# A change to a kernel

A Trainium2 kernel in raw Bass. Each change is traced through the code before it is run; then its result is given, and at the end why.

## The inputs

From the reference program:

~~~python
D_MODEL = 1024
BATCH = 1
SEQ = 256
DEPTH = 1
CHUNK = 64
Q_BLOCK = 128
SB_HEADS = 8
SB_HEAD_DIM = 64
SB_WIDTH = SB_HEADS * SB_HEAD_DIM
RW_HEADS = 8
RW_HEAD_DIM = 64
RW_WIDTH = RW_HEADS * RW_HEAD_DIM
W_LORA = 64
A_LORA = 64
G_LORA = 128
GN_EPS = RW_HEAD_DIM * 1e-5
N_BRANCH = 2
SB_COLS = 3 * SB_WIDTH
RW_COLS = 3 * RW_WIDTH + W_LORA + A_LORA + G_LORA
GATE_COLS = N_BRANCH * D_MODEL
IN_COLS = SB_COLS + RW_COLS + GATE_COLS
D_FF = ((8 * D_MODEL + 3 * 256 - 1) // (3 * 256)) * 256
RMS_EPS = 1e-6
MEM_LEN = 256
ATT_WIDTH = D_MODEL // 2
HEAD_DIM = 64
N_ATT_HEADS = ATT_WIDTH // HEAD_DIM
CONV_WIDTH = D_MODEL - ATT_WIDTH
CONV_K = 3
DILATED_PATTERNS = ((128, 1), (512, 4), (2048, 16))
N_MEM_HEADS = 4
MEM_HEAD_DIM = D_MODEL // N_MEM_HEADS
D_FF_2 = 4 * D_MODEL
NORM_EPS = 1e-6
NEG_INF = -1e30
IN_COLS_2 = 3 * ATT_WIDTH + 3 * CONV_WIDTH
_drawn_inputs = setup_inputs
def setup_inputs(seed=0):
    out = dict(first_inputs(seed))
    for name, value in second_inputs(seed + 1).items():
        if name != "x":
            out[name + "_2"] = value
    return out
def setup_inputs(seed=0):
    import zlib
    import numpy as np
    out = dict(_drawn_inputs(seed))
    spreads = {}
    factors = {'lnx_b': 4.558,
     'g_mix_2': 6.088,
     'g_attn_out_2': 8.0,
     'g_conv_out_2': 8.0,
     'g_xattn_2': 8.0,
     'g_mem_2': 8.0,
     'g_mlp_2': 7.439,
     'g_final_2': 2.725}
    for name, (base, spread) in spreads.items():
        noise = np.random.default_rng([zlib.crc32(name.encode()), seed]).standard_normal(out[name].shape)
        drawn = base * np.exp(spread * noise) if base else spread * noise
        out[name] = __import__('jax').numpy.asarray(drawn.astype(out[name].dtype))
    for name, factor in factors.items():
        out[name] = (out[name] * factor).astype(out[name].dtype)
    return out
~~~

## The kernel

This version passes the check below. Parts that the changes do not touch are left out, as marked.

~~~python
import concourse.bass as bass
from concourse import mybir
from contextlib import ExitStack
import numpy as np
P = 128
SEQ = 256
NT = SEQ // P
D = 1024
KD = D // P
HW = 512
NPAIR = HW // P
HD = 64
NH = HW // HD
CHUNK = 64
# ... lines 15 to 20 left out
MEM_HEADS = 4
RING = 3
# ... lines 23 to 39 left out
        at = sum(x.shape[1] for x in parts[kind])
# ... lines 41 to 70 left out
def block_kernel(nc, A, out, dbg=None):
# ... lines 72 to 79 left out
    with ctx:
        def at(name, kb, shape, dt=f32):
            return nc.alloc_sbuf_tensor_at(name, shape, dt, offset=BASE + int(kb * KB))
        sems = {}
        def sem(name):
            if name not in sems:
                sems[name] = ctx.enter_context(nc.semaphore(name))
            return sems[name]
# ... lines 88 to 99 left out
        W = 109
# ... lines 101 to 154 left out
        mh = at("mh", A0, [P, KD, SEQ], f32r)
        ml = at("ml", A0 + 8, [P, KD, SEQ], f32r)
        gmix = at("gmix", W + 38, [P, D])
        gffn = at("gffn", W + 42, [P, D])
        gfin = at("gfin", W + 46, [P, D])
        tmp = at("tmp", W + 16, [P, NT, D])
        junk = at("junk", W + 54, [P, D])
        dg_ = at("dg", W + 24, [P, NT, P])
        dg = {n: dg_ for n in ("n1", "n2", "n3", "n4", "n5")}
# ... lines 164 to 177 left out
        m2h = at("m2h", W + 28, [P, KD, SEQ], f32r)
        m2l = at("m2l", W + 36, [P, KD, SEQ], f32r)
        dz = at("dz", W + 50, [P, 2, 384])
        dp = at("dp", W + 53, [P, 2, 384])
        dq = at("dq", W + 56, [P, 2, 384])
        km = at("km", W + 59, [P, KD, SEQ])
        crs = at("crs", W + 67, [P, SEQ])
        ars = at("ars", W + 68, [P, SEQ])
        memhl = at("memhl", W + 71, [P, KD, 2, SEQ], f32r)
        memh, meml = memhl[:, :, 0], memhl[:, :, 1]
# ... lines 188 to 195 stand in the diff
        HALVES = ("p1", "p2", "fin")
        TURNED = ("n1", "mem", "n2", "n3", "n4", "n5")
        LATER = ("n1", "mem", "n2", "n3", "n4", "n5")
        EVENTS = {"sq": {n: 2 * NT if n in HALVES else NT for n in ORDER},
                  "sd": {n: 1 if n in LATER else NT for n in ORDER},
                  "x": {n: 2 * NT for n in ("n2", "n3", "n4", "n5", "fin")},
# ... lines 202 to 205 left out
        for n in ("T", "hi", "xT"):
            EVENTS[n] = {n: KD for n in TURNED}
# ... lines 208 to 211 left out
        PS = ctx.enter_context(nc.psum_tensor("PS", [P, 8 * 512], f32))
        def bank(b):
            return PS[:, b * 512:(b + 1) * 512]
        HALVED = {"qk": 4, "gate": 8, "km": 2, "qk2": 3, "fill": 16, "qm": 6}
# ... lines 216 to 229 left out
        def col(i, n=1):
            return small[:, i:i + n]
        EPS, GEPS = 0, 1
        NORM = {n: 2 + 6 * i for i, n in enumerate(["n1", "p1", "n2", "p2", "n3", "mem", "att", "n4", "n5", "fin"])}
        DMX, DL, DRL = 62, 78, 94
        SQ2 = 126
        MMX, MSUM = 110, 118
# ... lines 237 to 244 left out
        def rows_unit(w, k0, k, c0=0, n=D):
            units.append((lambda s: w[bass.ds(k0 * P + s, k * P), c0:c0 + n].rearrange("(k p) n -> p k n", p=P), n))
# ... lines 247 to 271 left out
        U_O2 = [rows_unit(A["w_out_2"], k, 2) for k in O2_TILE]
        U_QM = [cols_unit(A["w_q_mem_2"], 256 * c) for c in range(4)]
        U_OM = [rows_unit(A["w_o_mem_2"], 2 * i, 2) for i in range(4)]
# ... lines 275 to 304 left out
        def first(f):
# ... lines 306 to 362 left out
        def _(pe):
            def mm(o, l, r, start, stop, **kw):
                return nc.tensor.matmul(o, l, r, start=start, stop=stop, **kw)
# ... lines 366 to 372 left out
            def by_feature(u, hi, lo, b, st=None, between=None, later=0, amidst=None):
# ... lines 374 to 376 left out
                if st and u not in EARLY:
                    for k in range(kt):
                        pe.wait_ge(norm_sem(st, "hi"), nth(st, "hi", k + 1))
                        for f in range(n // P):
                            o = PS[:, b * 512 + f * SEQ:b * 512 + (f + 1) * SEQ]
                            fs = slice(f * P, (f + 1) * P)
                            mm(o, wh[:, k, fs], hi[:, k, :], k == 0 and f == 0, False, skip_group_check=True)
                            mm(o, wl[:, k, fs], hi[:, k, :], False, False, skip_group_check=True)
                        if between and k == 0:
                            between(k)
# ... lines 387 to 392 left out
                if u in EARLY:
                    w = EARLY[u]
                    for part in range(UNIT // w):
                        ks = range(part * w // n, (part + 1) * w // n)
                        if between:
                            between(part)
# ... lines 399 to 419 left out
                for f in range(n // P):
                    o = PS[:, b * 512 + f * SEQ:b * 512 + (f + 1) * SEQ]
                    for k in range(kt):
                        if amidst:
                            amidst(f, k)
                        fs = slice(f * P, (f + 1) * P)
                        mm(o, wh[:, k, fs], hi[:, k, :], k == 0, False)
                        mm(o, wh[:, k, fs], lo[:, k, :], False, False)
                        last = mm(o, wl[:, k, fs], hi[:, k, :], False, k == kt - 1)
                    if between and f < n // P - 1:
                        between(f)
                last.then_inc(sem("units_used"), 1)
            def by_feature_wide(u, both, banks, later=0, before=None, between=None, amidst=None, first=None):
                n = units[u][1]
                wh, wl = split(u, n, later)
                for f in range(2):
                    if before:
                        before(f)
                    fs = slice(f * P, (f + 1) * P)
                    o = bank(banks[f])
                    for k in range(KD):
                        if amidst:
                            amidst(f, k)
                        mm(o, wh[:, k, fs], both[:, k].rearrange("p a t -> p (a t)"), k == 0, False, skip_group_check=True)
                    for k in range(KD):
                        last = mm(o[:, 0:SEQ], wl[:, k, fs], both[:, k, 0], False, k == KD - 1, skip_group_check=True)
                    if f == 0:
                        if first:
                            last.then_inc(sem(first), 1)
# ... lines 449 to 455 stand in the diff
                nc_ = n // 512
                if end:
                    steps = [(k, t, c) for t in range(NT) for c in range(nc_) for k in range(kt)]
                else:
                    steps = [(k, t, c) for k in range(kt) for t in range(NT) for c in range(nc_)]
                for k, t, c in steps:
# ... lines 462 to 467 stand in the diff
                    if end and k == kt - 1 and (t, c) != (NT - 1, nc_ - 1):
                        last.then_inc(sem("part_done"), 1)
                        if between:
                            between(t, c)
                last.then_inc(sem("units_used"), 1)
# ... lines 473 to 478 left out
            def transpose_in(st, src, b, ready):
                for t in range(NT):
                    for f in range(KD):
# ... lines 482 to 486 left out
            def keys_around(st, u):
                def amidst(f, k):
                    if f == 1 and k in (0, 6):
                        for g in range(KD):
# ... lines 491 to 494 left out
            def early_rows(st):
                def between(t, c):
                    if (t, c) == (1, 0):
                        row_ready(st, 0, 0)
                        for g in (0, 1, 2, 3):
                            turn_in(st, xres, 0, g, alone)
                        row_ready(st, 0, 1)
                        for g in (4, 5, 6, 7):
                            turn_in(st, xres, 0, g, alone)
                return between
# ... lines 505 to 512 left out
            def scale_row(st, b):
                pe.wait_ge(norm_sem(st, "dg"), nth(st, "dg", 1))
                sts = ("mem", "n2") if st == "n2" else (st,)
                for n, s_ in enumerate(sts):
# ... lines 517 to 525 left out
            def first_rows(c):
                pe.wait_ge(sem(f"x_loaded{c}"), 16)
                for g in range(4 * c, 4 * c + 4):
                    for t in range(NT):
                        turn_in("n1", xres, t, g, first)
# ... lines 531 to 599 left out
            def pairs(l, r, done, b=2, crossed=False):
                for tt in range(NT):
                    for j in range(NPAIR):
                        for c in range(2):
                            ts = slice(tt * P + c * CHUNK, tt * P + (c + 1) * CHUNK)
# ... lines 605 to 720 left out
            for p_ in range(NPAIR):
# ... lines 722 to 730 left out
                last.then_inc(sem("logits"), 1)
# ... lines 732 to 752 left out
                last.then_inc(sem("pair_values"), 1)
# ... lines 754 to 864 left out
            for i, u in enumerate(U_O):
                pe.wait_ge(sem("merged"), i // 2 + 1)
                by_token(u, mh, ml, 2 * i, 4, i == 0, i == 3)
# ... lines 868 to 870 left out
            pe.wait_ge(norm_sem("mem", "xT"), nth("mem", "xT", KD))
            keys_around("n2", U_KM[0])
            def ffn(i, n=0):
                later = FF_STEP * n
                if i < FF_CHUNKS:
# ... lines 876 to 879 left out
                    else:
                        if i == 1:
                            pe.wait_ge(sem("summed"), halved("km", 1))
# ... lines 883 to 888 left out
                if i:
                    pe.wait_ge(sem("ff_h"), i + FF_BODY * n)
                    by_token(U_F["d", i - 1], fh[(i - 1) % 2], fl[(i - 1) % 2], 0, 4, i == 1, i == FF_CHUNKS, later)
# ... lines 892 to 899 left out
            for i, u in enumerate(U_QK2):
# ... lines 901 to 906 left out
                elif i == 3:
                    pe.wait_ge(sem("summed"), halved("km", 2))
                by_feature_wide(u, xhl, QK2_BANKS[i])
            pe.wait_ge(sem("summed"), halved("qk2", 1))
            by_token(U_V2[0], xh, xl, 0, 2, True, False)
            def dilated_logits(p_):
# ... lines 913 to 915 left out
                    pe.wait_ge(sem("logits_read"), NPAIR + p_)
                for e in range(2):
                    mm(PS[:, (4 + e) * 512:(4 + e) * 512 + P], q2[half(e), p_, 0:P], k2[half(e), p_, 0:P], True, True)
                for e in range(2):
# ... lines 920 to 935 stand in the diff
                for e in range(2):
                    last = mm(PS[half(e), o + P:o + SEQ], v2[:, 1, head(2 * p_ + e)], dq[:, e, SEQ:384], False, True, skip_group_check=True)
                last.then_inc(sem("pair_values"), 1)
            def dilated_fill(i):
                if i == 0:
                    pe.wait_ge(sem("summed"), halved("qk2", 3))
                by_feature_wide(FILL2[i], xhl if i < 6 else memhl, (0, 1), first="first_tile",
# ... lines 943 to 949 left out
            by_token(U_V2[1], xh, xl, 4, 2, False, True)
# ... lines 951 to 958 left out
            by_token(U_VM[0], memh, meml, 0, VM_BANKS, True, False)
            sum_rows(lambda j: an[:, j, :], 1, 2)
            by_token(U_VM[1], memh, meml, 2, VM_BANKS, False, False)
            by_token(U_VM[2], memh, meml, 4, VM_BANKS, False, False)
            sum_rows(lambda j: cv[:, 1, j, :], 2, 3)
            by_token(U_VM[3], memh, meml, 6, VM_BANKS, False, True)
            for i, u in enumerate(U_O2):
                pe.wait_ge(sem("half_xT"), NPAIR if i < 2 else 2 * NPAIR)
                if i == 0:
                    pe.wait_ge(sem("vm_ready"), 2)
                    pe.wait_ge(sem("c_sd"), 2)
                if i == 3:
                    pe.wait_ge(sem("vm_ready"), 4)
                by_token(u, m2h, m2l, O2_TILE[i], 0, i == 0, i == 3, 0, early_rows("n4") if i == 3 else None)
            late_rows("n4")
            def queries(i):
                by_feature_wide(U_QM[i], xhl, (0, 1), first="first_tile",
                                before=(lambda f: pe.wait_ge(sem("summed"), halved("qm", 2 * i - 3 + f))) if i > 1 else None)
            for i in range(2):
                if i == 0:
                    by_feature(U_QM[i], xh, xl, 2, "n4", lambda k: last_rows("n4"))
                    scale_row("n4", 3)
# ... lines 981 to 1017 stand in the diff
            logits(1)
# ... lines 1019 to 1034 stand in the diff
                if i < FF2_CHUNKS:
                    if i >= 2:
                        pe.wait_ge(sem("mlp_out"), i - 1 + FF2_BODY * n)
                    if i == 0:
                        by_feature(U_M["u", i], xh, xl, 2, "n5", lambda k: last_rows("n5"))
                        scale_row("n5", 3)
                    else:
                        by_feature_wide(U_M["u", i], xhl, MLP_BANKS[i % 2], later)
                if i:
                    pe.wait_ge(sem("mlp_h"), i + FF2_BODY * n)
                    by_token(U_M["d", i - 1], fh[(i - 1) % 2], fl[(i - 1) % 2], 0, 4, i == 1, i == FF2_CHUNKS, later)
# ... lines 1046 to 1068 left out
        def _(act):
            chain = [0]
            def A_(o, i, f, **kw):
                return nc.scalar.activation(o, i, f, **kw)
# ... lines 1073 to 1076 left out
            def second_halves(dst, banks):
                return A_(dst, tiles(banks)[:, :, 1], ACT.Copy)
            def hi(u, n=0, step=0):
                if u >= NU:
                    return
                act.wait_ge(raw_loaded[u % RING], 16 * (u // RING + 1) + 16 * (step // RING) * n)
                if u >= RING:
                    act.wait_ge(sem("units_used"), u - RING + 1 + step * n)
                A_(whi[u % RING][:], raw[u % RING][:], ACT.Copy).then_inc(sem("hi_done"), 1)
# ... lines 1086 to 1093 left out
            def deviation_halves(st, src, ready):
                c = NORM[st]
                for t in range(NT):
                    ready(t, 0)
                    A_(junk[:, 0:512], src(t, 0), ACT.Square, accum_out=col(c + t)).then_inc(norm_sem(st, "sq"), 1)
# ... lines 1099 to 1101 left out
                    A_(junk[:, 512:D], src(t, 1), ACT.Square, accum_out=col(c + 4 + t)).then_inc(norm_sem(st, "sq"), 1)
                    act.wait_ge(norm_sem(st, "sq"), nth(st, "sq", 2 * t + 2))
                    A_(col(c + 2 + t), col(c + 4 + t), ACT.Sqrt, scale=1.0 / D, bias=col(SQ2 + t)).then_inc(norm_sem(st, "sd"), 1)
            def squares(st, src, t):
                if t:
                    act.wait_ge(norm_sem(st, "sq"), nth(st, "sq", t))
                A_(junk[:], src, ACT.Square, accum_out=col(NORM[st] + t)).then_inc(norm_sem(st, "sq"), 1)
            def root(st):
                c = NORM[st]
                act.wait_ge(norm_sem(st, "sq"), nth(st, "sq", NT))
                A_(col(c + 2, NT), col(c, NT), ACT.Sqrt, scale=1.0 / D, bias=col(EPS)).then_inc(norm_sem(st, "sd"), 1)
            def row_out(st, dst, b, n=SEQ):
                act.wait_ge(norm_sem(st, "row"), nth(st, "row", 1))
                A_(dst, PS[:, b * 512:b * 512 + n], ACT.Copy).then_inc(norm_sem(st, "rs"), 1)
# ... lines 1116 to 1120 left out
                        .then_inc(norm_sem(st, "hi"), 1)
# ... lines 1122 to 1190 left out
            for t in range(NT):
                A_(sv[:, t, :], bank(2 + t), ACT.Copy, scale=col(NORM["n1"] + 4 + t)).then_inc(sem("sv_ready"), 1)
# ... lines 1193 to 1199 left out
            def values_tile(tt):
                act.wait_ge(sem("tok_T"), 2 + tt)
                A_(vt_[:, tt, :], bank(7), ACT.Copy).then_inc(sem("tok_ready"), 1)
# ... lines 1203 to 1210 left out
            for p_ in range(NPAIR):
                act.wait_ge(sem("logits"), p_ + 1)
# ... lines 1213 to 1222 left out
                A_(lfh[:], st2[:], ACT.Copy).then_inc(sem("sb_hi"), 1)
# ... lines 1224 to 1234 left out
                if p_:
                    act.wait_ge(sem("pair_values"), p_)
# ... lines 1237 to 1249 left out
            act.wait_ge(sem("pair_values"), NPAIR)
            for j in range(2):
                A_(sboh[:, 2 * j:2 * j + 2, :], bank(6 + j).rearrange("p (f t) -> p f t", f=2), ACT.Copy).then_inc(sem("sbo_hi"), 1)
# ... lines 1253 to 1259 left out
            def y_round(tt):
                act.wait_ge(sem("y_done"), tt + 1)
                A_(rwoh[:, :, tt * P:(tt + 1) * P], yc[:, :, tt * P:(tt + 1) * P], ACT.Copy).then_inc(sem("rwo_hi"), 1)
# ... lines 1263 to 1282 left out
            for i, u in enumerate(U_RO):
                act.wait_ge(sem("merge_sum"), i + 1)
                A_(mh[:, 4 * i:4 * i + 4, :], gates[:, 4 * i:4 * i + 4, :], ACT.Copy).then_inc(sem("merged_hi"), 1)
# ... lines 1286 to 1296 left out
            def post(st, base, u, b):
                deviation_halves(st, lambda t, c: bank(b + 2 * t + c), lambda t, c: part_ready(base, u, t, c))
            def pre(st, g, place, last_of, filler=0):
                act.wait_ge(norm_sem(st, "x"), nth(st, "x", 2))
                squares(st, xres[:, 0, :], 0)
                round_T(st, g, xh, 0, range(KD), place, last_of)
# ... lines 1303 to 1307 left out
                if filler:
                    act.wait_ge(sem("units_used"), U_KM[filler - 1] + 1)
                    second_halves(km[:, 2 * filler - 2:2 * filler, :], KM_BANKS).then_inc(sem("second"), 1)
# ... lines 1311 to 1314 left out
            def ffn(i, n=0):
# ... lines 1316 to 1335 left out
                A_(fh[i % 2][:].rearrange("p f t -> p (f t)"), fb[i % 2][:], ACT.Copy).then_inc(sem("ff_hi"), 1)
# ... lines 1337 to 1351 left out
            for i in range(1, 4):
                act.wait_ge(sem("units_used"), U_QK2[i] + 1)
                second_halves((q2, k2)[i // 2][:, 2 * (i % 2):2 * (i % 2) + 2, :], QK2_BANKS[i]).then_inc(sem("second"), 1)
                hi(U_QK2[i] + RING)
# ... lines 1356 to 1362 stand in the diff
                                  accum_out=col(DL + 4 * p_ + 2 * t + e))
                last.then_inc(sem("pair_weights"), 1)
            def fill_tile(i, f):
                return cv[:, i // 2, 2 * (i % 2) + f, :] if i < 6 else km[:, 2 * (i - 4) + f, :]
            def fill_second(i):
                for f in range(2):
# ... lines 1369 to 1372 left out
                    A_(fill_tile(i, f), bank(f)[:, SEQ:], ACT.Copy).then_inc(sem("second"), 1)
            dilated_exp(0)
            after(U_V2[1])
            for t in range(NT):
                A_(v2[:, t, :], bank(2 + t), ACT.Copy, scale=col(NORM["n3"] + 4 + t)).then_inc(sem("v2_ready"), 1)
# ... lines 1378 to 1391 stand in the diff
            def row_root(dst, n, b):
                act.wait_ge(sem("c_ss"), n)
                A_(dst[:], PS[:, b * 512:b * 512 + SEQ], ACT.Sqrt, scale=1.0 / HW, bias=col(EPS)).then_inc(sem("c_sd"), 1)
            def half_round(n, src):
                for j in range(NPAIR):
                    act.wait_ge(sem("half_n"), NPAIR * n + j + 1)
                    A_(m2h[:, NPAIR * n + j, :], src[:, j, :], ACT.Copy).then_inc(sem("half_hi"), 1)
            act.wait_ge(sem("pair_values"), NPAIR + NPAIR)
# ... lines 1400 to 1407 left out
            def values_evac(t):
                for c in range(2):
                    part_ready(PART_VM, U_VM[3], t, c)
                    A_(vm[:, t, c * 512:(c + 1) * 512], bank(VM_BANKS[2 * t + c]), ACT.Copy, scale=col(NORM["mem"] + 4 + t)) \
                        .then_inc(sem("vm_ready"), 1)
            values_evac(0)
            half_round(1, cv[:, 0])
            values_evac(1)
# ... lines 1416 to 1441 stand in the diff
            nc.scalar.preload_act_table_set("exp_and_others")
            def queries_second(i):
                for f in range(2):
                    if f:
                        act.wait_ge(sem("units_used"), U_QM[i] + 1)
# ... lines 1447 to 1468 stand in the diff
            for u in U_OM[:3]:
                hi(u + RING)
            pre("n5", "g_mlp_2", alone, alone_last)
            hi(U_OM[3] + RING)
            row_out("n5", rs, 3)
# ... lines 1474 to 1499 left out
            A_(xn[:, 1, 0:512], xn[:, 1, 0:512], ACT.Copy, scale=col(NORM["fin"] + 5)).then_inc(sem("result_act"), 1)
# ... lines 1501 to 1504 left out
        def _(dve):
# ... lines 1506 to 1511 left out
            def lo(u, n=0, step=0):
                if u >= NU:
                    return
                dve.wait_ge(sem("hi_done"), u + 1 + step * n)
                V.tensor_tensor(wlo[u % RING][:], raw[u % RING][:], whi[u % RING][:].bitcast(f32), ALU.subtract) \
                    .then_inc(sem("unit_split"), 1)
            def summed(dst, banks):
                return V.tensor_tensor(dst, tiles(banks)[:, :, 0], dst, ALU.add)
            def inverse(st):
                c = NORM[st]
                dve.wait_ge(norm_sem(st, "sd"), nth(st, "sd", 1))
                link(V.reciprocal(col(c + 4, NT), col(c + 2, NT)))
                for t in range(NT):
                    last = V.tensor_scalar(dg[st][:, t, :], C("ident"), col(c + 4 + t), None, ALU.mult)
# ... lines 1526 to 1528 left out
            def two(b):
                return bank(b).rearrange("p (f t) -> p f t", f=2)
            def rest_T(st, g, hi_, lo_, f0, fs, place, last_of):
                for f in fs:
                    dve.wait_ge(norm_sem(st, "hi"), nth(st, "hi", last_of(f) + 1))
                    b, c = place(f)
                    V.scalar_tensor_tensor(out=lo_[:, f0 + f, :], in0=PS[:, b * 512 + c * SEQ:b * 512 + (c + 1) * SEQ],
                                           scalar=par_col(g, f), in1=hi_[:, f0 + f, :].bitcast(f32),
                                           op0=ALU.mult, op1=ALU.subtract).then_inc(norm_sem(st, "xT"), 1)
            V.memset(col(EPS), 1e-6)
            V.memset(col(GEPS), HD * 1e-5).then_inc(sem("eps_set"), 1)
# ... lines 1540 to 1560 left out
            for i, u in enumerate(U_RW):
# ... lines 1562 to 1581 left out
                if i == 4:
# ... lines 1583 to 1587 left out
                    V.tensor_tensor(sg[:], cs[:], sg[:], ALU.subtract).then_inc(sem("cs"), 1)
# ... lines 1589 to 1672 left out
            def gate_unit(i):
# ... lines 1674 to 1681 left out
                if i % 2 == 0:
                    dve.wait_ge(sem("sb_hi"), i // 2 + 1)
                    dve.wait_ge(sem("sb_masked"), i // 2 + 1)
                    V.tensor_tensor(lfl[:], st2[:], lfh[:].bitcast(f32), ALU.subtract).then_inc(sem("sb_lf"), 1)
# ... lines 1686 to 1745 left out
            def y_rest(tt):
                dve.wait_ge(sem("rwo_hi"), tt + 1)
                t = slice(tt * P, (tt + 1) * P)
                V.tensor_tensor(rwol[:, :, t], yc[:, :, t], rwoh[:, :, t].bitcast(f32), ALU.subtract).then_inc(sem("rwo"), 1)
# ... lines 1750 to 1752 left out
            for j in range(2):
                dve.wait_ge(sem("sbo_hi"), j + 1)
                V.tensor_tensor(sbol[:, 2 * j:2 * j + 2, :], bank(6 + j).rearrange("p (f t) -> p f t", f=2),
                                sboh[:, 2 * j:2 * j + 2, :].bitcast(f32), ALU.subtract).then_inc(sem("sb_evac"), 2)
# ... lines 1757 to 1780 left out
            for i, u in enumerate(U_RO):
# ... lines 1782 to 1785 left out
                V.tensor_tensor(ml[:, 4 * i:4 * i + 4, :], gates[:, 4 * i:4 * i + 4, :], mh[:, 4 * i:4 * i + 4, :].bitcast(f32),
                                ALU.subtract).then_inc(sem("merged"), 1)
# ... lines 1788 to 1798 left out
            def post(st, gain, loaded, b, then):
# ... lines 1800 to 1802 left out
                for t in range(NT):
                    for c in range(2):
                        h = slice(512 * c, 512 * c + 512)
                        dve.wait_ge(norm_sem(st, "sq"), nth(st, "sq", 2 * t + c + 1))
                        V.tensor_tensor(tmp[:, t, h], bank(b + 2 * t + c), gain[:, h], ALU.mult).then_inc(norm_sem(st, "y"), 1)
# ... lines 1808 to 1821 left out
            def residual(base, u, b, then):
                for t in range(NT):
                    for c in range(2):
                        h = slice(512 * c, 512 * c + 512)
                        part_ready(base, u, t, c)
                        V.tensor_tensor(xres[:, t, h], xres[:, t, h], bank(b + 2 * t + c), ALU.add).then_inc(norm_sem(then, "x"), 1)
                        if then != "fin" and (t, c) in ((0, 1), (1, 0)):
                            lo_piece(u - 1 + RING, 512 * t, 512 * t + 512)
            def key_sum(j):
                dve.wait_ge(sem("second"), halved("km", j + 1))
                summed(km[:, 2 * j:2 * j + 2, :], KM_BANKS).then_inc(sem("summed"), 1)
# ... lines 1833 to 1852 left out
            def key_scale(j):
                dve.wait_ge(sem("summed"), halved("km", j + 1))
                link(V.tensor_tensor(km[:, 2 * j:2 * j + 2, :], km[:, 2 * j:2 * j + 2, :], spread(rs_mem), ALU.mult))
            dve.wait_ge(norm_sem("n2", "rs"), nth("n2", "rs", 1))
            def ffn(i, n=0):
# ... lines 1858 to 1879 left out
                V.tensor_tensor(fl[i % 2][:].rearrange("p f t -> p (f t)"), fb[i % 2][:],
                                fh[i % 2][:].rearrange("p f t -> p (f t)").bitcast(f32), ALU.subtract).then_inc(sem("ff_h"), 1)
# ... lines 1882 to 1895 left out
            for i, u in enumerate(U_QK2):
# ... lines 1897 to 1906 left out
            def fill_evac(i, f):
                dst = cv[:, i // 2, 2 * (i % 2) + f, :] if i < 6 else km[:, 2 * (i - 4) + f, :]
                dve.wait_ge(sem("second"), halved("fill", 2 * i + f + 1))
                V.tensor_tensor(dst, bank(f)[:, 0:SEQ], dst, ALU.add).then_inc(sem("summed"), 1)
# ... lines 1911 to 1914 left out
            def dilated_max(p_):
                z = PS[:, 4 * 512:6 * 512].rearrange("p (e n) -> p e n", e=2)[:, :, 0:384]
                dve.wait_ge(sem("logits"), NPAIR + p_ + 1)
                if p_:
                    dve.wait_ge(sem("pair_weights"), NPAIR + p_)
                V.scalar_tensor_tensor(out=dz[:], in0=z, scalar=HD ** -0.5, in1=C("dil").unsqueeze(1).broadcast_to([P, 2, 384]),
                                       op0=ALU.mult, op1=ALU.add).then_inc(sem("logits_read"), 1)
# ... lines 1922 to 1935 stand in the diff
            for p_ in range(NPAIR):
                if p_:
                    dilated_max(p_)
                    dilated_weights(p_)
                fill_evac(2 * p_, 0)
# ... lines 1941 to 1965 left out
            def half_rest(n, src):
                for j in range(NPAIR):
                    dve.wait_ge(sem("half_hi"), NPAIR * n + j + 1)
                    V.tensor_tensor(m2l[:, NPAIR * n + j, :], src[:, j, :], m2h[:, NPAIR * n + j, :].bitcast(f32), ALU.subtract) \
# ... lines 1970 to 1974 left out
            lo(U_VM[0] + RING)
            half_rest(0, an)
            lo(U_VM[1] + RING)
            half_norm(1, crs, "g_conv_out_2", lambda j: cv[:, 0, j, :], cv[:, 0])
# ... lines 1979 to 1986 stand in the diff
                if i == 0:
                    dve.wait_ge(sem("units_used"), U_QM[i] + 1)
                    V.tensor_tensor(qm[:, 0:2, :], two(2), spread(rs), ALU.mult).then_inc(sem("qm_evac"), 1)
                    return
                for f in range(2):
                    dst = qm[:, 2 * i + f, :]
                    dve.wait_ge(sem("second"), halved("qm", 2 * i + f - 1))
                    V.tensor_tensor(dst, bank(f)[:, 0:SEQ], dst, ALU.add).then_inc(sem("summed"), 1)
                    dve.wait_ge(sem("summed"), halved("qm", 2 * i + f - 1))
                    last = V.tensor_tensor(dst, dst, rs, ALU.mult)
# ... lines 1997 to 2034 stand in the diff
                lo(u + RING)
            residual(PART_OM, U_OM[3], 0, "n5")
            pre("n5", "g_mlp_2", alone, alone_last, U_OM[3])
            dve.wait_ge(norm_sem("n5", "rs"), nth("n5", "rs", 1))
            def mlp(i, n=0):
# ... lines 2040 to 2055 left out
                V.tensor_tensor(fl[i % 2][:].rearrange("p f t -> p (f t)"), fb[i % 2][:],
                                fh[i % 2][:].rearrange("p f t -> p (f t)").bitcast(f32), ALU.subtract).then_inc(sem("mlp_h"), 1)
# ... lines 2058 to 2070 left out
            for t in range(NT):
                dve.wait_ge(norm_sem("fin", "sd"), nth("fin", "sd", t + 1))
                last = V.reciprocal(col(c + 4 + t), col(c + 2 + t))
# ... lines 2074 to 2078 left out
                for h in (slice(0, 512), slice(512, D))[t:]:
                    V.scalar_tensor_tensor(out=xn[:, t, h], in0=xres[:, t, h], scalar=col(c + 4 + t), in1=gfin[:, h],
# ... lines 2081 to 2084 left out
def kernel(**inputs):
# ... lines 2086 to 2095 left out
    for name, a in given.items():
        arrays[f"in_{name}_dram"] = a
        A[name] = nc.dram_tensor(f"in_{name}_dram", a.shape, _mybir.dt.from_np(a.dtype), kind="ExternalInput").ap()
# ... lines 2099 to 2102 left out
~~~

## The check

Each version is built for the chip and then run in the instruction-level simulator with its race detector on. The run must end, and the outputs must be finite and agree with the reference within bounds. A version can fail by a data race, a semaphore race, a deadlock, NaN or inf, wrong values, a read of memory that it has not written, or a refusal by the build. The simulator fills memory that was never written with NaN and refuses most reads of bytes that still belong to an earlier tile.

## Change 1, to the kernel above

~~~diff
--- before.py
+++ after.py
@@ -188,8 +188,15 @@
         mem = at("mem", W + 87, [P, NT, D])
         vm = at("vm", W + 87, [P, NT, D])
         qm = at("qm", W, [P, KD, SEQ])
+        kmh = at("kmh", W + 79, [P, KD, SEQ], f32r)
+        kml = at("kml", W + 59, [P, KD, SEQ], f32r)
+        vmh = at("vmh", W + 71, [P, NT, D], f32r)
+        vml = at("vml", W + 87, [P, NT, D], f32r)
+        qmh = at("qmh", W + 28, [P, KD, SEQ], f32r)
+        qml = at("qml", W + 36, [P, KD, SEQ], f32r)
+        mql = [at(f"mql{i}", W + 52 + 2 * i, [P, NT, SEQ], f32r) for i in range(2)]
         mp = [at(f"mp{i}", W + 8 + 4 * i, [P, NT, SEQ]) for i in range(2)]
-        mq = [at(f"mq{i}", W + 10 + 4 * i, [P, NT, SEQ]) for i in range(2)]
+        mqh = [at(f"mqh{i}", W + 10 + 4 * i, [P, NT, SEQ], f32r) for i in range(2)]
         omh = at("omh", W + 16, [P, KD, SEQ], f32r)
         oml = at("oml", W + 24, [P, KD, SEQ], f32r)
         ORDER = ["n1", "mem", "p1", "n2", "p2", "n3", "n4", "n5", "fin"]
@@ -449,7 +456,7 @@
                         if between:
                             between()
                 last.then_inc(sem("units_used"), 1)
-            def by_token(u, hi, lo, k0, b, first, end, later=0, between=None):
+            def by_token(u, hi, lo, k0, b, first, end, later=0, between=None, second_tile=None):
                 n = units[u][1]
                 kt = UNIT // n
                 wh, wl = split(u, n, later)
@@ -462,6 +469,8 @@
                     ts = slice(t * P, (t + 1) * P)
                     o = bank(b[t * nc_ + c] if isinstance(b, tuple) else b + t * nc_ + c)
                     ns = slice(c * 512, (c + 1) * 512)
+                    if second_tile and t == 1 and k == 0 and c == 0:
+                        second_tile()
                     mm(o, hi[:, k0 + k, ts], wh[:, k, ns], first and k == 0, False)
                     mm(o, hi[:, k0 + k, ts], wl[:, k, ns], False, False)
                     last = mm(o, lo[:, k0 + k, ts], wh[:, k, ns], False, end and k == kt - 1)
@@ -920,16 +929,16 @@
                     last = mm(PS[:, (4 + e) * 512 + P:(4 + e) * 512 + 384], q2[half(e), p_, P:SEQ], k2[half(e), p_, :], True, True)
                 last.then_inc(sem("logits"), 1)
             def dilated_turn(p_):
-                pe.wait_ge(sem("d_w"), p_ + 1)
+                pe.wait_ge(sem("weights_scaled"), p_ + 1)
                 if p_ == 0:
                     pe.wait_ge(sem("v2_ready"), 2)
                 for e in range(2):
                     for c in range(3):
                         o = (2 + e) * 512 + c * P
                         last = nc.tensor.transpose(PS[:, o:o + P], dp[:, e, c * P:(c + 1) * P], C("ident"))
-                last.then_inc(sem("d_T"), 1)
+                last.then_inc(sem("weights_T"), 1)
             def dilated_values(p_):
-                pe.wait_ge(sem("d_q"), p_ + 1)
+                pe.wait_ge(sem("weights_out"), p_ + 1)
                 o = (6 + p_ // 2) * 512 + p_ % 2 * SEQ
                 for e in range(2):
                     mm(PS[half(e), o:o + SEQ], v2[:, 0, head(2 * p_ + e)], dq[:, e, 0:SEQ], True, False, skip_group_check=True)
@@ -981,37 +990,44 @@
                 else:
                     queries(i)
             def logits(h):
-                pe.wait_ge(sem("qm_evac"), h + 1)
+                pe.wait_ge(sem("qm_split"), h + 1)
+                if h == 0:
+                    pe.wait_ge(sem("kv_split"), 2)
                 if h >= 2:
                     pe.wait_ge(sem("m_exp"), 2 * (h - 1))
                 for t in range(NT):
+                    o = PS[:, (2 + h % 2) * 512 + t * SEQ:(2 + h % 2) * 512 + (t + 1) * SEQ]
+                    ts = slice(t * P, (t + 1) * P)
                     for e in range(2):
-                        last = mm(PS[:, (2 + h % 2) * 512 + t * SEQ:(2 + h % 2) * 512 + (t + 1) * SEQ],
-                                  qm[:, 2 * h + e, t * P:(t + 1) * P], km[:, 2 * h + e, :], e == 0, e == 1)
-                last.then_inc(sem("m_z"), 1)
+                        mm(o, qmh[:, 2 * h + e, ts], kmh[:, 2 * h + e, :], e == 0, False)
+                        mm(o, qmh[:, 2 * h + e, ts], kml[:, 2 * h + e, :], False, False)
+                        last = mm(o, qml[:, 2 * h + e, ts], kmh[:, 2 * h + e, :], False, e == 1)
+                last.then_inc(sem("logits"), 1)
             def weights_T(h):
-                pe.wait_ge(sem("m_p"), h + 1)
+                pe.wait_ge(sem("weights_scaled"), NPAIR + h + 1)
                 if h >= 2:
                     pe.wait_ge(sem("m_q"), h - 1)
                 for mt in range(NT):
                     for t in range(NT):
                         b = (4 + h % 2) * 512 + mt * SEQ + t * P
                         last = nc.tensor.transpose(PS[:, b:b + P], mp[h % 2][:, t, mt * P:(mt + 1) * P], C("ident"))
-                last.then_inc(sem("m_T"), 1)
+                last.then_inc(sem("weights_T"), 1)
             def outputs(h):
                 pe.wait_ge(sem("m_q"), h + 1)
                 if h >= 2:
                     pe.wait_ge(sem("om"), 2 * (h - 1))
                 for e in range(2):
+                    o = PS[:, (6 + h % 2) * 512 + e * SEQ:(6 + h % 2) * 512 + (e + 1) * SEQ]
+                    fs = slice((2 * h + e) * P, (2 * h + e + 1) * P)
                     for mt in range(NT):
-                        last = mm(PS[:, (6 + h % 2) * 512 + e * SEQ:(6 + h % 2) * 512 + (e + 1) * SEQ],
-                                  vm[:, mt, (2 * h + e) * P:(2 * h + e + 1) * P], mq[h % 2][:, mt, :], mt == 0, mt == 1)
-                last.then_inc(sem("m_o"), 1)
+                        mm(o, vmh[:, mt, fs], mqh[h % 2][:, mt, :], mt == 0, False)
+                        mm(o, vmh[:, mt, fs], mql[h % 2][:, mt, :], False, False)
+                        last = mm(o, vml[:, mt, fs], mqh[h % 2][:, mt, :], False, mt == 1)
+                last.then_inc(sem("pair_values"), 1)
             def memory_out(i):
-                if i == 0:
-                    pe.wait_ge(sem("m_exp"), 2 * MEM_HEADS)
                 pe.wait_ge(sem("om"), 2 * (i + 1))
-                by_token(U_OM[i], omh, oml, 2 * i, 0, i == 0, i == 3, 0, early_rows("n5") if i == 3 else None)
+                by_token(U_OM[i], omh, oml, 2 * i, 0, i == 0, i == 3, 0, early_rows("n5") if i == 3 else None,
+                         (lambda: pe.wait_ge(sem("m_exp"), 2 * MEM_HEADS)) if i == 0 else None)
             logits(0)
             queries(2)
             weights_T(0)
@@ -1019,16 +1035,17 @@
             queries(3)
             weights_T(1)
             logits(2)
-            logits(3)
             outputs(0)
             outputs(1)
+            logits(3)
             weights_T(2)
+            memory_out(0)
             weights_T(3)
-            memory_out(0)
             outputs(2)
+            memory_out(1)
             outputs(3)
-            for i in range(1, MEM_HEADS):
-                memory_out(i)
+            memory_out(2)
+            memory_out(3)
             late_rows("n5")
             def mlp(i, n=0):
                 later = FF2_STEP * n
@@ -1356,7 +1373,7 @@
             hi(U_V2[0] + RING)
             nc.scalar.preload_act_table_set("exp_and_others")
             def dilated_exp(p_):
-                act.wait_ge(sem("d_max"), p_ + 1)
+                act.wait_ge(sem("row_max"), p_ + 1)
                 for t, r in enumerate((slice(0, P), slice(P, 384))):
                     for e in range(2):
                         last = A_(dp[:, e, r], dz[:, e, r], ACT.Exp, bias=col(DMX + 4 * p_ + 2 * t + e),
@@ -1378,14 +1395,14 @@
             for p_ in range(NPAIR):
                 if p_:
                     hi(FILL2[2 * p_ - 1] + RING)
-                    act.wait_ge(sem("d_T"), p_)
+                    act.wait_ge(sem("weights_T"), p_)
                     dilated_exp(p_)
                 fill_second(2 * p_)
                 hi(FILL2[2 * p_] + RING)
-                act.wait_ge(sem("d_T"), p_ + 1)
+                act.wait_ge(sem("weights_T"), p_ + 1)
                 if p_:
                     act.wait_ge(sem("pair_values"), NPAIR + p_)
-                A_(dq[:], PS[:, 2 * 512:4 * 512].rearrange("p (e n) -> p e n", e=2)[:, :, 0:384], ACT.Copy).then_inc(sem("d_q"), 1)
+                A_(dq[:], PS[:, 2 * 512:4 * 512].rearrange("p (e n) -> p e n", e=2)[:, :, 0:384], ACT.Copy).then_inc(sem("weights_out"), 1)
                 fill_second(2 * p_ + 1)
             hi(FILL2[NH - 1] + RING)
             nc.scalar.preload_act_table_set("sqrt_and_others")
@@ -1416,26 +1433,31 @@
             hi(U_VM[2] + RING)
             hi(U_VM[3] + RING)
             nc.scalar.preload_act_table_set("sqrt_and_others")
-            for u in U_O2[:3]:
+            for i, u in enumerate(U_O2[:3]):
                 hi(u + RING)
+                if i == 0:
+                    act.wait_ge(sem("vm_ready"), 4)
+                    A_(vmh[:], vm[:], ACT.Copy).then_inc(sem("kv_hi"), 1)
+                elif i == 1:
+                    A_(kmh[:], km[:], ACT.Copy).then_inc(sem("kv_hi"), 1)
             pre("n4", "g_xattn_2", alone, alone_last)
             hi(U_O2[3] + RING)
             row_out("n4", rs, 3)
             def exponents(h):
-                act.wait_ge(sem("m_max"), h + 1)
+                act.wait_ge(sem("row_max"), NPAIR + h + 1)
                 if h >= 2:
-                    act.wait_ge(sem("m_T"), h - 1)
+                    act.wait_ge(sem("weights_T"), NPAIR + h - 1)
                 for t in range(NT):
                     A_(mp[h % 2][:, t, :], PS[:, (2 + h % 2) * 512 + t * SEQ:(2 + h % 2) * 512 + (t + 1) * SEQ], ACT.Exp,
                        bias=col(MMX + 2 * h + t), scale=256 ** -0.5, accum_out=col(MSUM + 2 * h + t)) \
                         .then_inc(sem("m_exp"), 1)
             def weights_evac(h):
-                act.wait_ge(sem("m_T"), h + 1)
+                act.wait_ge(sem("weights_T"), NPAIR + h + 1)
                 if h >= 2:
-                    act.wait_ge(sem("m_o"), h - 1)
-                A_(mq[h % 2][:].rearrange("p m t -> p (m t)"), bank(4 + h % 2), ACT.Copy).then_inc(sem("m_q"), 1)
+                    act.wait_ge(sem("pair_values"), 2 * NPAIR + h - 1)
+                A_(mqh[h % 2][:].rearrange("p m t -> p (m t)"), bank(4 + h % 2), ACT.Copy).then_inc(sem("weights_out"), 1)
             def outputs_hi(h):
-                act.wait_ge(sem("m_o"), h + 1)
+                act.wait_ge(sem("pair_values"), 2 * NPAIR + h + 1)
                 A_(omh[:, 2 * h:2 * h + 2, :], bank(6 + h % 2).rearrange("p (e t) -> p e t", e=2), ACT.Copy) \
                     .then_inc(sem("om_hi"), 1)
             hi(U_QM[0] + RING)
@@ -1447,22 +1469,29 @@
                     else:
                         act.wait_ge(sem("first_tile"), 8 + i)
                     A_(qm[:, 2 * i + f, :], bank(f)[:, SEQ:], ACT.Copy).then_inc(sem("second"), 1)
+            def queries_hi(i):
+                act.wait_ge(sem("qm_evac"), i + 1)
+                A_(qmh[:, 2 * i:2 * i + 2, :], qm[:, 2 * i:2 * i + 2, :], ACT.Copy).then_inc(sem("qm_hi"), 1)
+            queries_hi(0)
             queries_second(1)
+            queries_hi(1)
             exponents(0)
             hi(U_QM[1] + RING)
             queries_second(2)
             weights_evac(0)
+            queries_hi(2)
             exponents(1)
             hi(U_QM[2] + RING)
             queries_second(3)
             weights_evac(1)
+            queries_hi(3)
             exponents(2)
-            exponents(3)
             outputs_hi(0)
             outputs_hi(1)
+            exponents(3)
             weights_evac(2)
+            hi(U_QM[3] + RING)
             weights_evac(3)
-            hi(U_QM[3] + RING)
             nc.scalar.preload_act_table_set("sqrt_and_others")
             outputs_hi(2)
             outputs_hi(3)
@@ -1922,14 +1951,14 @@
                 dve.wait_ge(sem("logits_read"), NPAIR + p_ + 1)
                 for t, r in enumerate((slice(0, P), slice(P, 384))):
                     last = V.tensor_reduce(out=col(DMX + 4 * p_ + 2 * t, 2), in_=dz[:, :, r], axis=AX.X, op=ALU.max, negate=True)
-                last.then_inc(sem("d_max"), 1)
+                last.then_inc(sem("row_max"), 1)
             def dilated_weights(p_):
                 dve.wait_ge(sem("pair_weights"), NPAIR + p_ + 1)
                 link(V.reciprocal(col(DRL + 4 * p_, 4), col(DL + 4 * p_, 4)))
                 for t, r in enumerate((slice(0, P), slice(P, 384))):
                     for e in range(2):
                         last = V.tensor_scalar(dp[:, e, r], dp[:, e, r], col(DRL + 4 * p_ + 2 * t + e), None, ALU.mult)
-                last.then_inc(sem("d_w"), 1)
+                last.then_inc(sem("weights_scaled"), 1)
             dilated_max(0)
             dilated_weights(0)
             lo(U_V2[1] + RING)
@@ -1979,8 +2008,12 @@
             half_rest(1, cv[:, 0])
             lo(U_VM[2] + RING)
             lo(U_VM[3] + RING)
-            for u in U_O2[:2]:
-                lo(u + RING)
+            lo(U_O2[0] + RING)
+            dve.wait_ge(sem("kv_hi"), 1)
+            V.tensor_tensor(vml[:], vm[:], vmh[:].bitcast(f32), ALU.subtract).then_inc(sem("kv_split"), 1)
+            lo(U_O2[1] + RING)
+            dve.wait_ge(sem("kv_hi"), 2)
+            V.tensor_tensor(kml[:], km[:], kmh[:].bitcast(f32), ALU.subtract).then_inc(sem("kv_split"), 1)
             residual(PART_O2, U_O2[3], 0, "n4")
             pre("n4", "g_xattn_2", alone, alone_last, U_O2[3])
             def mem_queries(i):
@@ -1997,38 +2030,56 @@
                 last.then_inc(sem("qm_evac"), 1)
             dve.wait_ge(norm_sem("n4", "rs"), nth("n4", "rs", 1))
             def head_max(h):
-                dve.wait_ge(sem("m_z"), h + 1)
+                dve.wait_ge(sem("logits"), 2 * NPAIR + h + 1)
                 link(V.tensor_reduce(out=col(MMX + 2 * h, 2), in_=bank(2 + h % 2).rearrange("p (t m) -> p t m", t=2), axis=AX.X,
                                      op=ALU.max, negate=True))
-                V.tensor_scalar(col(MMX + 2 * h, 2), col(MMX + 2 * h, 2), 256 ** -0.5, None, ALU.mult).then_inc(sem("m_max"), 1)
+                V.tensor_scalar(col(MMX + 2 * h, 2), col(MMX + 2 * h, 2), 256 ** -0.5, None, ALU.mult).then_inc(sem("row_max"), 1)
             def head_weights(h):
                 dve.wait_ge(sem("m_exp"), 2 * h + 2)
                 link(V.reciprocal(col(MSUM + 2 * h, 2), col(MSUM + 2 * h, 2)))
                 for t in range(NT):
                     last = V.tensor_scalar(mp[h % 2][:, t, :], mp[h % 2][:, t, :], col(MSUM + 2 * h + t), None, ALU.mult)
-                last.then_inc(sem("m_p"), 1)
+                last.then_inc(sem("weights_scaled"), 1)
             def outputs_rest(h):
                 dve.wait_ge(sem("om_hi"), h + 1)
                 V.tensor_tensor(oml[:, 2 * h:2 * h + 2, :], bank(6 + h % 2).rearrange("p (e t) -> p e t", e=2),
                                 omh[:, 2 * h:2 * h + 2, :].bitcast(f32), ALU.subtract).then_inc(sem("om"), 2)
+            def queries_rest(i):
+                qs = slice(2 * i, 2 * i + 2)
+                dve.wait_ge(sem("qm_hi"), i + 1)
+                V.tensor_tensor(qml[:, qs, :], qm[:, qs, :], qmh[:, qs, :].bitcast(f32), ALU.subtract).then_inc(sem("qm_split"), 1)
+            def weights_rest(h):
+                dve.wait_ge(sem("weights_out"), NPAIR + h + 1)
+                if h >= 2:
+                    dve.wait_ge(sem("pair_values"), 2 * NPAIR + h - 1)
+                V.tensor_tensor(mql[h % 2][:].rearrange("p m t -> p (m t)"), bank(4 + h % 2),
+                                mqh[h % 2][:].rearrange("p m t -> p (m t)").bitcast(f32), ALU.subtract).then_inc(sem("m_q"), 1)
             mem_queries(0)
             lo(U_QM[0] + RING)
+            queries_rest(0)
             mem_queries(1)
             head_max(0)
+            queries_rest(1)
             head_weights(0)
             lo(U_QM[1] + RING)
             mem_queries(2)
             head_max(1)
+            queries_rest(2)
             head_weights(1)
+            weights_rest(0)
             lo(U_QM[2] + RING)
             mem_queries(3)
+            weights_rest(1)
+            queries_rest(3)
             head_max(2)
-            head_max(3)
             head_weights(2)
-            head_weights(3)
             outputs_rest(0)
             outputs_rest(1)
+            head_max(3)
+            head_weights(3)
+            weights_rest(2)
             lo(U_QM[3] + RING)
+            weights_rest(3)
             outputs_rest(2)
             outputs_rest(3)
             for u in U_OM[:2]:
~~~

### Trace

1. Hunks in order.
   - Buffers: `kmh` W+79..87, `kml` W+59..67, `vmh` W+71..79, `vml` W+87..95, `qmh` W+28..36, `qml` W+36..44, `mql` W+52..54 and W+54..56. `mq` becomes f32r `mqh`.
   - `by_token` gains `second_tile`.
   - PE: the dilated semaphores are renamed; `logits` and `outputs` use three f32r products; `memory_out` defers its `m_exp` wait; the tail is reordered.
   - ACT: dilated renames, `vmh`/`kmh` copies in the U_O2 loop, shared counts, `queries_hi`, new order.
   - DVE: `row_max`, `weights_scaled`, `vml`/`kml`, `queries_rest`, `weights_rest`, new order.

2. `vmh`, `kmh` over `memhl` (W+71..87). Can PE still be reading it? ACT waits `vm_ready` 4. The increments come from `values_evac`, each behind `part_ready(PART_VM, U_VM[3], t, c)`, and U_VM[3] is the last printed reader of `memh`/`meml`. The `kmh` copy follows that wait in the same stream.

3. Does the `kmh` copy see a final `km`? DVE work on `km` precedes the `half_norm(1, ...)` call: after that call only `half_rest`, `lo` and the new subtractions are printed before `residual`. ACT's `half_round(1, cv[:, 0])` waits `half_n` 8, raised by that call, and VectorE is strict FIFO. `half_round(1)` comes before `values_evac(1)`, hence before the copy. The scaling lines of `km` are left out, but their place is bounded this way.

4. In-place residuals: `kml` has `km`'s bytes, `vml` has `vm`'s. Input and output match element for element, `tensor_tensor` has no split-port mode, and `kv_hi` 1 and 2 show that ACT has read the sources. PE's `kv_split` 2 in `logits(0)` covers both, and `outputs` comes later on PE.

5. `qmh`/`qml` cover `m2h`/`m2l`. The first write waits `qm_evac` 1, and DVE raises it after `units_used` U_QM[0]+1, so U_O2 has finished reading. `oml` (W+24..32) overlaps `qmh` at W+28..32. `oml` head 2 lands on `qmh` head 0 and head 3 on head 1. `outputs_rest(2)` needs `om_hi` 3, hence `pair_values` 11 from `outputs(2)`, which PE issues after `logits(0)` through `logits(3)`; matmuls complete in program order. No live `qmh` byte is hit.

6. `mql[1]` shares W+54..56 with `junk` and `dp`; `mql[0]` overlaps `dz` and `dp`. The n4 squares finish before n4 `sd`, which DVE awaited in `inverse`. The n5 squares need n5 `x`, from `residual` after U_OM[3], which PE issues after `outputs(3)`. The dilated uses ended before U_O2.

7. Shared counts. `logits`: 4 from the first loop, 4 dilated, so head h is 8+h+1, and DVE waits `2 * NPAIR + h + 1`. `pair_values` likewise: 8+h+1. `row_max`, `weights_scaled`, `weights_T` and `weights_out` have 4 dilated increments, then 4+h+1. Each has one incrementing engine (DVE, DVE, PE, ACT), so no threshold has two possible sources. Eight names come in and nine go, so the semaphore total does not grow.

8. Buffer reuse at h=2: `exponents` waits `weights_T` 5 (head 0 transposed). `weights_evac` and `weights_rest` wait `pair_values` 9, i.e. `outputs(0)` done; that itself followed `m_q` 1, so DVE's read of `mqh[0]` is over as well. h=3 gives 6 and 10. For h=0 and h=1 these bytes have no older head.

9. Banks. `logits(0)` writes bank 2 after `qm_split` 1, behind DVE's read of `two(2)`. `logits(1)` writes bank 3, and ACT reached `queries_hi(1)` only after `row_out("n4", rs, 3)`. Banks 4/5: ACT reads first, DVE waits `weights_out`, and `weights_T(2)` waits `m_q` 1, now DVE's increment, so both readers are done. Banks 6/7: `outputs(2)` waits `om` 2 and `outputs(3)` waits `om` 4.

10. Accumulation flags: within each half bank the group opens at e==0 or mt==0 and closes on the third product of the last trip. The second half's start clears the bank's bits, but the first half is already complete. Operands are f32r on both sides, moving width 256, stationary width 128. DVE's subtractions take at most one PSUM input.

11. `memory_out(0)` opens in banks 0,1 on `om` 2. Could `queries(3)` results still be unread? DVE runs `mem_queries(3)` before `outputs_rest(0)`, and its reads follow ACT's `second`, so `om` 2 covers both. Steps for i=0 run (k,t,c): (0,0,0), (0,0,1), then (0,1,0), where `second_tile` waits `m_exp` 8 before bank 2. Both logits banks are then read. The later `weights_T(3)`, `outputs(2)` and `outputs(3)` touch 5, 6 and 7 only.

12. Cycle hunt, first trips. `mem_queries(0)` → `queries_hi(0)` → `queries_rest(0)` gives `qm_split` 1. `queries_second(1)`, `mem_queries(1)`, then `queries_hi(1)` precedes `exponents(0)`; `head_max(0)` needs only `logits(0)`. `queries_rest(1)` then gives 2, and `head_weights(0)` gets `m_exp` 2. PE's `queries(2)` needs `summed` from `mem_queries(1)`, already given.

13. Middle: ACT `weights_evac(0)` needs `weights_T(0)`, which needs only `head_weights(0)`. `queries_hi(2)` needs `mem_queries(2)`; `exponents(1)` needs `head_max(1)` and `logits(1)`. DVE `queries_rest(2)` needs `queries_hi(2)`, placed before `exponents(1)`. `weights_rest(0)` has its count. After `queries(3)`, `weights_evac(1)` needs `weights_T(1)`; then `queries_hi(3)`, `weights_rest(1)` and `queries_rest(3)` advance.

14. End: `logits(2)`, `outputs(0)`, `outputs(1)` have `m_q` 1 and 2. `exponents(2)`, `outputs_hi(0)`, `outputs_hi(1)` and their rests follow. `logits(3)` has `m_exp` 4, so `exponents(3)` gives 8 before PE needs it in `memory_out(0)`. `weights_evac(2)` needs `weights_T(2)`, issued before `memory_out(0)`. `hi(U_QM[3] + RING)` needs its unit loaded and `queries(3)` used. `weights_T(3)` → `weights_rest(3)` → `outputs(3)`; `memory_out(1)` needs `om` 4, already given, and 2 and 3 get 6 and 8. No wait points backwards.

15. `early_rows("n5")` reuses transpose banks after `om` 8, and DVE passed `weights_rest(3)` before that. No hazard opens there.

16. Nothing found fails. The extra products add residual precision, so values should stay close. The riskiest new access is the `vmh`/`kmh` write over `memhl`, closed by `act.wait_ge(sem("vm_ready"), 4)`; next is `memory_out(0)` in banks 0,1, closed by `om` 2. What stays open is unprinted placement of other buffers such as `rs` and `xhl`, and earlier use of the new names. The forecast is a pass.

Verdict before the run: it passes the check (chance of passing: 85 in 100).

### Result

The version passed the check. It also gave the right result on a Trainium2 chip.

## Why change 1 passed

A near version read memory that it had not written, or went out of bounds:

~~~text
RuntimeError: Attempt to read data for sbuf tensor gfin_123 (id: 80) accessed memory that's potentially conflicting with
  - vmh_158 (line 82, 
~~~

From that version to this one:

~~~diff
--- before.py
+++ after.py
@@ -191,5 +191,5 @@
         kmh = at("kmh", W + 79, [P, KD, SEQ], f32r)
         kml = at("kml", W + 59, [P, KD, SEQ], f32r)
-        vmh = at("vmh", W + 44, [P, NT, D], f32r)
+        vmh = at("vmh", W + 71, [P, NT, D], f32r)
         vml = at("vml", W + 87, [P, NT, D], f32r)
         qmh = at("qmh", W + 28, [P, KD, SEQ], f32r)
~~~

The easiest break is where `vmh` is placed. At `[P, NT, D]` in f32r it takes 8 KiB per partition.

In the near version `at("vmh", W + 44, ...)` covered W+44 to W+52. `gfin = at("gfin", W + 46, [P, D])` holds W+46 to W+50, so it lay wholly inside. The final gain is read at the very end as `in1=gfin[:, h]`, after ACT had copied `vm` into `vmh`. The message names exactly this pair: a read of `gfin_123` conflicting with `vmh_158`. The deciding rule comes from the message and the code: a fixed-offset tensor may not be written over another whose contents are still to be read, and no semaphore restores lost bytes.

`at("vmh", W + 71, ...)` covers W+71 to W+79, the lower half of `memhl` (W+71 to W+87). Those bytes are dead once the last U_VM unit has used `memh` and `meml`. The copy sits behind `act.wait_ge(sem("vm_ready"), 4)`, whose increments follow `part_ready(PART_VM, U_VM[3], t, c)`. `kmh` takes the upper half, later in the same ACT stream.

The trace in hindsight. The forecast was right. Step 2 decided it: `vmh` and `kmh` go over `memhl` only after `vm_ready` 4. One sentence of step 3 is false in part: it calls the scaling lines of `km` left out, but the multiply in `key_scale`, for tiles `2 * j` and `2 * j + 1`, is printed; the verdict does not hang on it. Recounted: `row_max` and the three weights semaphores give 4+h+1, `logits` and `pair_values` 8+h+1; `om` reaches 2, 4, 6, 8; eight semaphore names come in and nine go. Step 3 partly rested on left-out lines, since neither the calls of `key_scale`, nor any scaling of the `km` tiles that `fill_evac` writes, nor the `half_n` increment is printed; step 16 said other placements were open. The trace never set `vmh` against `gfin`, though both offsets were printed. The pass settles the doubts on unseen buffers and earlier uses of the new names for the simulator, and the chip gave the right result.

To carry over. When a change adds tensors at fixed SBUF offsets, compute each one's byte range and list every tensor it covers, including ones loaded early and read only at the end. For each covered tensor, find the last reader and the wait that puts it before the first new write.
